# A change to a kernel

A Trainium2 kernel in Tile. Each change is traced through the code before it is run; then its result is given, and at the end why.

## The inputs

From the reference program:

~~~python
D_MODEL = 1024
BATCH = 1
SEQ = 1024
DEPTH = 1
DEC_BATCH = 8
DEC_SEQ = 4
PAST_LEN = 4096
PAGE_SIZE = 128
A_WINDOWS = (128, 512, 2048)
A_DILATIONS = (1, 4, 16)
A_GROUPS = 3
A_HEADS = 8
A_HEAD_DIM = 64
A_WIDTH = A_GROUPS * A_HEADS * A_HEAD_DIM
A_OUT = A_HEADS * A_HEAD_DIM
A_BLOCK = 128
GLA_HEADS = 4
GLA_DK = 128
GLA_DV = 256
GLA_QK = GLA_HEADS * GLA_DK
GLA_V = GLA_HEADS * GLA_DV
GLA_RANK = 16
GLA_NORMALIZER = 16.0
GLA_CHUNK = 64
PEER_HEADS = 8
PEER_NKEYS = 128
PEER_EXPERTS = PEER_NKEYS * PEER_NKEYS
PEER_DQ = 256
PEER_TOPK = 16
PEER_BLOCK = 128
REL_BUCKETS = 32
REL_MAX_DIST = 2048
REL_HEADS = A_GROUPS * A_HEADS
IN_SPLITS = (A_WIDTH, A_WIDTH, A_WIDTH, GLA_QK, GLA_QK, GLA_V, GLA_RANK, GLA_V, D_MODEL, D_MODEL)
IN_WIDTH = 3 * A_WIDTH + 2 * GLA_QK + 2 * GLA_V + GLA_RANK + 2 * D_MODEL
DEEPNORM_ALPHA = (2.0 * DEPTH) ** 0.25
DEEPNORM_BETA = (8.0 * DEPTH) ** -0.25
LN_EPS = 1e-5
NEG_INF = -1e30
kernel_name = 'hybrid_dilated_gla_peer_step'
def setup_inputs(seed: int = 0) -> dict:
    key = jax.random.key(seed)
    ks = jax.random.split(key, 24)
    f32 = jnp.float32
    nrm = lambda k, s: jax.random.normal(k, s, f32)
    wb = [min(w, PAST_LEN) for w in A_WINDOWS]
    return {
        'x_prompt': nrm(ks[0], (BATCH, SEQ, D_MODEL)),
        'x_sample': nrm(ks[1], (DEC_BATCH, DEC_SEQ, D_MODEL)),
        'cache_kv_a1': nrm(ks[2], (DEPTH, DEC_BATCH, wb[0], 2, A_HEADS, A_HEAD_DIM)),
        'cache_kv_a2': nrm(ks[3], (DEPTH, DEC_BATCH, wb[1], 2, A_HEADS, A_HEAD_DIM)),
        'cache_kv_a3': nrm(ks[4], (DEPTH, DEC_BATCH, wb[2], 2, A_HEADS, A_HEAD_DIM)),
        'state_gla': 0.3 * nrm(ks[5], (DEPTH, DEC_BATCH, GLA_HEADS, GLA_DK, GLA_DV)),
        'rel_bias': 0.1 * nrm(ks[6], (REL_BUCKETS, REL_HEADS)),
        'w_in': nrm(ks[7], (DEPTH, D_MODEL, IN_WIDTH)) * D_MODEL ** -0.5,
        'w_gla_gate2': nrm(ks[8], (DEPTH, GLA_RANK, GLA_QK)) * GLA_RANK ** -0.5,
        'b_gla_gate': 0.1 * nrm(ks[9], (DEPTH, GLA_QK)),
        'g_gla_norm': 1.0 + 0.02 * nrm(ks[10], (DEPTH, GLA_V)),
        'w_branch_a': nrm(ks[11], (DEPTH, A_OUT, D_MODEL)) * A_OUT ** -0.5,
        'w_branch_b': nrm(ks[12], (DEPTH, GLA_V, D_MODEL)) * GLA_V ** -0.5,
        'w_out': nrm(ks[13], (DEPTH, D_MODEL, D_MODEL)) * (D_MODEL ** -0.5 * DEEPNORM_BETA),
        'ln1_g': 1.0 + 0.02 * nrm(ks[14], (DEPTH, D_MODEL)),
        'ln1_b': 0.02 * nrm(ks[15], (DEPTH, D_MODEL)),
        'w_peer_query': nrm(ks[16], (DEPTH, D_MODEL, PEER_HEADS * PEER_DQ)) * D_MODEL ** -0.5,
        'peer_sub_keys': nrm(ks[17], (DEPTH, PEER_HEADS, 2, PEER_NKEYS, PEER_DQ // 2)) * (PEER_DQ // 2) ** -0.5,
        'peer_u': nrm(ks[18], (DEPTH, PEER_EXPERTS, D_MODEL)) * D_MODEL ** -0.5,
        'peer_v': nrm(ks[19], (DEPTH, PEER_EXPERTS, D_MODEL)) * (PEER_HEADS ** -0.5 * DEEPNORM_BETA),
        'ln2_g': 1.0 + 0.02 * nrm(ks[20], (DEPTH, D_MODEL)),
        'ln2_b': 0.02 * nrm(ks[21], (DEPTH, D_MODEL)),
    }
def setup_inputs(seed=0):
    import zlib
    import numpy as np
    out = dict(_drawn_inputs(seed))
    spreads = {}
    factors = {'rel_bias': 23.592, 'g_gla_norm': 22.904, 'ln2_g': 8.723, 'ln2_b': 8.1}
    for name, (base, spread) in spreads.items():
        noise = np.random.default_rng([zlib.crc32(name.encode()), seed]).standard_normal(out[name].shape)
        drawn = base * np.exp(spread * noise) if base else spread * noise
        out[name] = __import__('jax').numpy.asarray(drawn.astype(out[name].dtype))
    for name, factor in factors.items():
        out[name] = (out[name] * factor).astype(out[name].dtype)
    return out
~~~

## The kernel

This version passes the check below. Parts that the changes do not touch are left out, as marked.

~~~python
import math
from collections import deque
from contextlib import ExitStack
import numpy as np
import concourse.bass as bass
import concourse.tile as tile
from concourse import mybir
F32 = mybir.dt.float32
F32R = mybir.dt.float32r
I32 = mybir.dt.int32
U32 = mybir.dt.uint32
F16 = mybir.dt.float16
# ... lines 13 to 17 left out
P = 128
T = 512
NS = 32
TW = T + NS
D = 1024
ALPHA = 2.0 ** 0.25
# ... lines 24 to 27 left out
DENSE = ((1, 0), (1, 1), (0, 2), (0, 3))
LATE = 100000
EARLY = 100
MARK = None
DECRATE = 0.35
DECGATE = 0
# ... lines 34 to 39 stand in the diff
LNPOOL = (1, 1)
LNG = ([[0, 1, 2, 3]], [[0, 1, 2, 3, 4]], [[0, 1], [2, 3]])
TKC = 0
TKM = 0
TKA = 1
# ... lines 45 to 53 stand in the diff
AHEAD = 6
class Ctx:
    pass
def tile_hybrid_step(ctx, tc, I, O, dbg=None):
    nc = tc.nc
    dbg = dbg or {}
    V = nc.vector
    cpool = ctx.enter_context(tc.tile_pool(name="cpool", bufs=1))
    sp = ctx.enter_context(tc.tile_pool(name="sp", bufs=1))
    pp = ctx.enter_context(tc.tile_pool(name="pp", bufs=1, space=PSUM))
    dp = ctx.enter_context(tc.tile_pool(name="dp", bufs=1, space=DRAM))
# ... lines 65 to 70 left out
    def nm(s):
        uid[0] += 1
        return f"{s}_{uid[0]}"
    def ps(shape=(P, 512), dt=F32):
        return pp.tile(list(shape), dt, tag="ps", bufs=4, name=nm("ps"))
    def pb(shape=(P, 512), dt=F32):
        return pp.tile(list(shape), dt, tag="pb", bufs=3, name=nm("pb"))
    def pc(shape=(P, 512), dt=F32):
        return pp.tile(list(shape), dt, tag="pc", bufs=1, name=nm("pc"))
    def sb(shape, tag, bufs, dt=F32):
        return sp.tile(list(shape), dt, tag=tag, bufs=bufs, name=nm(tag))
    def page(shape, dt=F32):
        return sb(shape, "pg", 10, dt)
    def t2(shape, dt=F32):
        return sb(shape, "t2", 8, dt)
    def tb(shape, dt=F32):
        return sb(shape, "tb", 9, dt)
    def tq(shape, dt=F32):
        return sb(shape, "tq", 6, dt)
    def const(key, dt=F32):
        t = cpool.tile(list(I[key].shape), dt, name=key, tag=key)
        nc.sync.dma_start(t, I[key])
# ... lines 93 to 97 left out
    def copy_act(out, in_, scale=1.0):
        nc.scalar.activation(out, in_, AF.Copy, scale=scale)
    alt, busy = [0], [False]
    def copy_any(out, in_):
        alt[0] += 1
        if alt[0] % 2 or busy[0]:
            copy_act(out, in_)
        else:
            V.tensor_copy(out, in_)
    def split_into(src, hi, lo, dve=False):
        copy_act(hi, src)
        if dve:
            V.tensor_sub(lo, src, hi)
# ... lines 111 to 117 stand in the diff
        r = load_w_(src, shape, dve)
        tc.cur_priority = keep
        return r
# ... lines 121 to 130 stand in the diff
        return hi, lo
    def mm3(out, lh, ll, rh, rl, first, last):
        nc.tensor.matmul(out, lh, rh, start=first, stop=False)
        nc.tensor.matmul(out, ll, rh, start=False, stop=False)
        nc.tensor.matmul(out, lh, rl, start=False, stop=last)
    def rsqrt(v, n, parts=P, tag="", scale=None):
# ... lines 137 to 140 left out
        if scale:
            V.tensor_scalar(ve[:parts, :n], v, scale, EPS, ALU.mult, ALU.add)
        else:
            V.tensor_scalar(ve[:parts, :n], v, EPS, None, ALU.add)
        V.tensor_scalar(h[:parts, :n], ve[:parts, :n].bitcast(I32), 1, None, ALU.logical_shift_right)
        V.tensor_scalar(r0[:parts, :n], h[:parts, :n], -1.0, RSQRT_MAGIC, ALU.mult, ALU.add)
        r = r0[:parts, :n].bitcast(F32)
        for _ in range(3):
            V.scalar_tensor_tensor(a[:parts, :n], r, -0.5, r, ALU.mult, ALU.mult)
            V.tensor_mul(a[:parts, :n], a[:parts, :n], ve[:parts, :n])
            rn = sb([P, 1 if tag else 8], tag + "nw", 8)
            V.scalar_tensor_tensor(rn[:parts, :n], a[:parts, :n], 1.5, r, ALU.add, ALU.mult)
            r = rn[:parts, :n]
        return r
    def debug(key, ap):
        if key in dbg:
            nc.sync.dma_start(dbg[key], ap)
    lanes = {}
    def lane(key, rate):
        lanes.setdefault(key, [deque(), rate, 0.0])[1] = rate
    def post(key, label, gen):
        lanes[key][0].append((label, gen))
# ... lines 163 to 179 left out
    def drain(key):
        while lanes[key][0]:
            step(lanes[key])
    rv = dp.tile([3, 8, 384], F32, name="rv")
    biasd = dp.tile([3, P, 8, 256], F32, name="biasd")
    def bias_tiles():
        flip = tb([P, P])
        nc.sync.dma_start(flip, I["c_flip"])
        for g in range(3):
            oh = tb([33, 384])
# ... lines 190 to 192 left out
            r_ = tb([8, 384])
            V.tensor_copy(r_, p_[:8, :384])
            nc.sync.dma_start(rv[g], r_)
        for g in range(3):
            for q in range(4):
                yield
                raw = tb([P, 2, 256])
# ... lines 200 to 203 left out
                bt = tb([P, 512])
                copy_act(bt, p_)
                nc.sync.dma_start(biasd[g, :, 2 * q:2 * q + 2].rearrange("p h k -> p (h k)"), bt)
    sgd = dp.tile([2, 8, P, TW], F32, name="sgd")
    kprev = [dp.tile([P, 4, P], F32, name="kprev0")] + [dp.tile([P, 4, T], F32, name=f"kprev{g}") for g in (1, 2)]
    vprev = [dp.tile([P, 1, 512], F32, name="vprev0")] + [dp.tile([P, 4, 512], F32, name=f"vprev{g}") for g in (1, 2)]
    x1d = dp.tile([2 * T + NS, D], F32, name="x1d")
    s_all = sb([P, 32, NS], "cc", 1)
    s_qk, s_gqk = s_all[:, :24], s_all[:, 24:].rearrange("d (a h) t -> d a h t", a=2)
    qd = dp.tile([4, 2, P, 512], F32, name="qd")
# ... lines 214 to 219 stand in the diff
    s_rb = dp.tile([NS, 1024], F32, name="s_rb")
    state = [None] * 4
    def pack_out(dst, g, c0, c1):
        if g == 0:
            return dst[:, c0:c1]
        return dst.rearrange("d (r i) -> d r i", r=4)[:, :, c0 // 4:c1 // 4]
# ... lines 226 to 229 left out
    class XT:
        def __init__(self):
            self.h = [page([P, 4, TW], F32R) for _ in range(2)]
            self.l = [page([P, 4, TW], F32R) for _ in range(2)]
        def __call__(self, k, c0, c1):
            return self.h[k // 4][:, k % 4, c0:c1], self.l[k // 4][:, k % 4, c0:c1]
    def attend(b, g, hp, q, k, vP, ot, stat):
        bias = tb([P, 2, 256])
        nc.sync.dma_start(bias, biasd[g][:, 2 * hp:2 * hp + 2])
        np_ = 0 if b == 0 else 1 if g == 0 else 4
        if np_:
            pk, pv = tb([P, 4, P]), tb([P, 4, P])
            nc.sync.dma_start(pk[:, :np_], kprev[g][:, hp, :np_ * P].rearrange("d (p i) -> d p i", i=P))
            nc.sync.dma_start(pv[:, :np_], vprev[g][:, :np_, hp * P:(hp + 1) * P])
        def keys(p, c):
# ... lines 245 to 256 left out
        for pp in range(2):
            p_ = [pb([P, 2, 256]) for _ in range(2)]
            j0 = []
            for p2 in range(2):
                p = 2 * pp + p2
                j0.append(0 if keys(p, 0) is not None else P)
                for c in range(j0[p2] // P, 2):
                    for r in range(2):
                        rows = slice(64 * r, 64 * r + 64)
                        nc.tensor.matmul(p_[r][:, p2, c * P:(c + 1) * P], q[rows, p * P:(p + 1) * P], keys(p, c)[rows], start=True, stop=True)
            s2 = []
            parts = [(0, 2)] if j0[0] == j0[1] else [(0, 1), (1, 2)]
            for r in range(2):
                h = 2 * hp + r
                s_ = tb([P, 2, 256])
                s2.append(s_)
                for a, e in parts:
                    j = j0[a]
                    if F_TTR:
                        for p2 in range(a, e):
                            V.tensor_tensor_reduce(s_[:, p2, j:], p_[r][:, p2, j:], bias[:, r, j:], 1.0, -3e38, ALU.add, ALU.max, stat[:, 2 * pp + p2, h:h + 1])
# ... lines 278 to 280 left out
                if F_TTR:
                    V.tensor_scalar(stat[:, 2 * pp:2 * pp + 2, h], stat[:, 2 * pp:2 * pp + 2, h], -1.0, None, ALU.mult)
                for p2 in range(2):
                    p, j = 2 * pp + p2, j0[p2]
                    nc.scalar.activation(s_[:, p2, j:], s_[:, p2, j:], AF.Exp, bias=stat[:, p, h:h + 1], accum_out=stat[:, p, 32 + h:33 + h])
            yield
            for p2 in range(2):
                p, c0 = 2 * pp + p2, j0[p2] // P
# ... lines 289 to 306 left out
    def mix(og, stats):
        sm_, sl_ = [], []
        for g in range(3):
# ... lines 310 to 312 left out
            for lst, src in ((sm_, p_[:8]), (sl_, p_[32:40])):
                dst = tb([8, T])
                lst.append(dst)
# ... lines 316 to 319 left out
        mn = tb([8, T])
# ... lines 321 to 333 left out
        e8 = tb([8, 4, P])
# ... lines 335 to 344 left out
    def gla_head(b, h, lat, qe, ke, kd, ebl, vb, on, ss):
# ... lines 346 to 349 left out
        kn = tb([P, 4, P])
        copy_act(kn.rearrange("p i d -> p (i d)"), p_)
# ... lines 352 to 354 left out
        at = tb([P, 4, P])
        V.tensor_tensor(at.bitcast(I32), p_.bitcast(I32), cmask[:, None, :].to_broadcast([P, 4, P]), ALU.bitwise_and)
        yield
        S = state[h]
        for i in range(4):
            v_ = vb[:, i, h2 * 256:(h2 + 1) * 256]
            po = pb()[:, :256]
            if S is None:
                for c in range(2):
                    nc.tensor.matmul(po[c * 64:c * 64 + 64], at[:, i, c * 64:c * 64 + 64], v_, start=True, stop=c == 0)
            else:
                nc.tensor.matmul(po, at[:, i], v_, start=True, stop=False)
            for c in range(2):
                r = slice(c * 64, c * 64 + 64)
# ... lines 369 to 375 stand in the diff
                    nc.tensor.matmul(po[r], qe[:, ci * 64:(ci + 1) * 64], S, start=False, stop=True)
                    V.scalar_tensor_tensor(Sn, S, ebl[:, ci:ci + 1], pS, ALU.mult, ALU.add)
                S = Sn
            o_ = on[:, i, h2 * 256:(h2 + 1) * 256]
            copy_act(o_, po)
            sq = tb([P, 256])
            nc.scalar.activation(sq, o_, AF.Square, accum_out=ss[:, i, h2:h2 + 1])
            yield
        state[h] = S
        if b == 1:
            nc.sync.dma_start(O["st_p"][h], S)
    def gla_norm(j, on, ss, done):
        gn = tb([P, 512])
        nc.sync.dma_start(gn, I["gn"][j * 512:(j + 1) * 512][None, :].to_broadcast([P, 512]))
        ms = sb([P, 8], "ms", 2)
        V.tensor_scalar(ms, ss.rearrange("p i h -> p (i h)"), 1.0 / 256, None, ALU.mult)
        rs = rsqrt(ms, 8)
        for i in range(4):
            for h2 in range(2):
                o_ = on[:, i, h2 * 256:(h2 + 1) * 256]
                V.scalar_tensor_tensor(o_, o_, rs[:, 2 * i + h2:2 * i + h2 + 1], gn[:, h2 * 256:(h2 + 1) * 256], ALU.mult, ALU.mult)
        done.append(j)
        yield
    def rows_of(toks, src, xs, cols=None):
        outs = [(ps() if i < 4 else (pb if busy[0] else pc)())[:m] for i, m in toks]
        for k in range(8):
            tick()
            wh, wl = load_w(src[:, k], [P, 512])
            for p_, (i, m) in zip(outs, toks):
                if i < 4 and cols:
                    h, l = [cols(v, i) for v in xs(k, 0, T)]
                else:
                    h, l = xs(k, i * P, i * P + m)
                mm3(p_, h, l, wh, wl, k == 0, k == 7)
        return outs
    def phase_a(b):
        mark(f"att{b}")
        dec = b == 0
        busy[0] = b == 1
        shapes = lambda d: (TW if d else T, [(0, 256), (256, TW)] if d else [(0, 512)], [(i, P) for i in range(4)] + [(4, NS)] * d)
        W, segs, toks = shapes(dec)
        row0 = lambda i: 2 * T if i == 4 else b * T + i * P
        x = XT()
        for k in range(8):
# ... lines 420 to 427 stand in the diff
                    for (p_, c0, c1) in out:
                        h, l = xs(k, c0, c1)
                        mm3(p_[:width, :c1 - c0], wh[:, k - k0], wl[:, k - k0], h, l, k == 0, k == nk - 1)
            return out
        def proj_T(ci):
            tick()
            tick()
# ... lines 435 to 446 stand in the diff
        og, stats = [], []
        for g in range(3):
            vP = page([P, 4, 512])
            for i, p_ in enumerate(dense_N(I["wN"][g], x, lambda v, i: xcols(v, g, i))):
                if i < 4:
                    copy_any(vP[:, i], p_)
                else:
                    sv_ = t2([NS, 512])
# ... lines 455 to 460 left out
            elif b == 1:
                nc.sync.dma_start(O["v1"] if g else O["v0"], vP if g else vP[:, 3])
            ot = page([P, 4, TW])
            og.append(ot)
            stat = sb([P, 4, 40], "stat", 4)
            stats.append(stat)
            nc.gpsimd.memset(stat, 0.0)
            for hp in range(4):
                qk = []
                for a in range(2):
                    t = t2([P, T])
                    qk.append(t)
                    for (p_, c0, c1) in proj_T(g * 8 + 4 * a + hp):
                        e = min(c1, T)
                        o = pack_out(t, g, c0, e)
                        i_ = nat_in(p_[:, :e - c0], g)
                        if a and not busy[0]:
                            V.tensor_copy(o, i_)
                        else:
                            copy_act(o, i_, 1.0 if a else 0.125)
                        if c1 > T:
                            copy_act(s_qk[:, a * 12 + g * 4 + hp], p_[:, T - c0:c1 - c0], 1.0 if a else 0.125)
# ... lines 483 to 487 left out
                elif b == 1:
                    nc.sync.dma_start(O["kT1"][:, hp] if g else O["kT0"][:, hp], k_ if g else k_[:, 384:512])
                if b == 0 and g == 0 and hp == 0:
                    drain("att")
                post("att", f"satt{b}", attend(b, g, hp, *qk, vP, ot, stat))
# ... lines 493 to 500 stand in the diff
                post("dec", "dec", sample_attention())
            gate(n)
        drain("att")
        debug(f"oa{b}", oa[:, :, :T])
# ... lines 505 to 508 left out
        for (p_, c0, c1) in dense_T(I["wab"], 8, x, 16):
            V.tensor_copy(ab[:16, c0:c1], p_[:16, :c1 - c0])
        lat = page([P, 4, T])
        lad = t2([NS, T]) if dec else None
# ... lines 513 to 515 left out
        for i, m, t, u in las:
            p_ = ps()
# ... lines 518 to 525 left out
        if dec:
            nc.sync.dma_start(s_la, lad)
        ons, normed_ = [], []
        for j in range(2):
            vb = page([P, 4, 512])
            for i, p_ in enumerate(dense_N(I["wN"][3 + j], x)):
                if i < 4:
                    copy_any(vb[:, i], p_)
                else:
                    sv_ = t2([NS, 512])
# ... lines 536 to 538 left out
            ons.append(on)
            ss = sb([P, 4, 2], "ss", 2)
            for h2 in range(2):
                h = 2 * j + h2
                p_b = ps()
# ... lines 544 to 555 left out
                for (p_, c0, c1) in proj_T(24 + h):
                    e = min(c1, T)
                    V.scalar_tensor_tensor(eb[:, c0:e], p_[:, :e - c0], P ** -0.5, eb[:, c0:e], ALU.mult, ALU.mult)
                    if c1 > T:
                        V.tensor_scalar(s_gqk[:, 0, h], p_[:, T - c0:c1 - c0], P ** -0.5, None, ALU.mult)
                for (p_, c0, c1) in proj_T(28 + h):
                    e = min(c1, T)
                    V.tensor_mul(enb[:, c0:e], p_[:, :e - c0], enb[:, c0:e])
                    V.tensor_mul(ekd[:, c0:e], p_[:, :e - c0], ekd[:, c0:e])
                    if c1 > T:
                        V.tensor_copy(s_gqk[:, 1, h], p_[:, T - c0:c1 - c0])
                post("gla", f"lin{b}", gla_head(b, h, lat, eb, enb, ekd, ebl, vb, on, ss))
            post("gla", f"lin{b}", gla_norm(j, on, ss, normed_))
        obp = []
# ... lines 570 to 576 stand in the diff
            outs = dense_N(I["wN"][5 + j], x)
            while j not in normed_:
                step(lanes["gla"])
            on = ons[j]
            for i, p_ in enumerate(outs):
                si = t2([P, 512])
                m = NS if i == 4 else P
                nc.scalar.activation(si[:m], p_, AF.Tanh, scale=0.5)
                if i == 4:
                    V.scalar_tensor_tensor(si[:m], si[:m], 1.0, p_, ALU.add, ALU.mult)
                    nc.gpsimd.tensor_scalar(si[:m], si[:m], 0.5, None, ALU.mult)
                    nc.sync.dma_start(s_rb[:, j * 512:(j + 1) * 512], si[:NS])
                    continue
                V.scalar_tensor_tensor(on[:, i], on[:, i], 0.5, p_, ALU.mult, ALU.mult)
                V.scalar_tensor_tensor(on[:, i], si, 1.0, on[:, i], ALU.add, ALU.mult)
            ob = page([P, 4, TW])
            obp.append(ob)
            for c in range(4):
                p_ = ps()
# ... lines 596 to 600 left out
        if dec:
            rb_done.append(True)
        W, segs, toks = shapes(not dec)
        if not dec:
            copy_act(oa[:, :, T:], oad)
            for j in range(2):
                copy_act(obp[j][:, :, T:], obd[:, j])
        oah = page([P, 4, TW], F32R)
        oal = page([P, 4, TW], F32R)
# ... lines 610 to 622 stand in the diff
        mark(f"mrgB{b}")
        obh, obl = [], []
        for i in range(2):
            obh.append(page([P, 4, TW], F32R))
            obl.append(page([P, 4, TW], F32R))
            for k in range(4):
                split_into(obp[i][:, k, :W], obh[i][:, k, :W], obl[i][:, k, :W], dve=k % 2 == 0)
        mh, ml = [], []
        for c in range(8):
            if c % 4 == 0:
                mh.append(page([P, 4, TW], F32R))
                ml.append(page([P, 4, TW], F32R))
            sg = gate_in(1, c)
            tick()
            for (p_, c0, c1) in dense_T(I["wb"][c], 8, lambda k, c0, c1: (obh[k // 4][:, k % 4, c0:c1], obl[k // 4][:, k % 4, c0:c1])):
                V.tensor_mul(sg[:, c0:c1], sg[:, c0:c1], p_[:, :c1 - c0])
            V.tensor_add(sg[:, :W], sg[:, :W], ma[c // 4][:, c % 4, :W])
            split_into(sg[:, :W], mh[c // 4][:, c % 4, :W], ml[c // 4][:, c % 4, :W], dve=c % 2 == 1)
        mark(f"wout{b}")
        x1 = []
        sums = row_sums(len(toks), toks[-1][1])
        for i, m in toks:
            if i % 2 == 0:
                pg2 = page([P, 2, D])
            x1.append(pg2[:m, i % 2])
            nc.sync.dma_start(x1[i], I["xn"][row0(i):row0(i) + m])
        mx_ = lambda k, c0, c1: (mh[k // 4][:, k % 4, c0:c1], ml[k // 4][:, k % 4, c0:c1])
        for j in range(2):
            for i, p_ in enumerate(dense_N(I["wo"][j], mx_)):
                xx = x1[i][:, j * 512:(j + 1) * 512]
                V.scalar_tensor_tensor(xx, xx, ALPHA, p_, ALU.mult, ALU.add, accum_out=sums[:toks[i][1], i, j:j + 1])
        ln = page([P, 2, D])
        load_norm("ln1", ln[:, 0], ln[:, 1])
        x1T = XT()
        def normed(i):
            m = toks[i][1]
            nc.sync.dma_start(x1d[row0(i):row0(i) + m], x1[i])
            for hf in range(2):
                p_ = ps()
                for k4 in range(4):
                    k = hf * 4 + k4
                    nc.tensor.transpose(p_[:, k4 * P:k4 * P + m], x1[i][:, k * P:(k + 1) * P], ident[:m, :m])
                src = p_.rearrange("d (k i) -> d k i", k=4)[:, :, :m]
                h_ = x1T.h[hf][:, :, i * P:i * P + m]
                copy_act(h_, src)
                V.tensor_sub(x1T.l[hf][:, :, i * P:i * P + m], src, h_)
        layer_norm(x1, sums, ln[:, 0], ln[:, 1], [m for _, m in toks], LNG[b], each=normed)
        if dec:
            drain("dec")
            r_ = sb([P, 2, 1024], "cc", 1, F16)
# ... lines 673 to 676 left out
        return x1T
    def query(b, plan, x1T, hold):
        mark(f"query{b}")
        if not hold:
            hold += [page([P, 16, P]), page([P, 4, 2, 8, 2, 16])]
            nc.sync.dma_start(hold[0], I["subk"])
        toks = [(i, NS if i == 4 else P) for i in plan]
        best = {}
        for i in plan:
            v = sb([P, 2, 2, 2, 16], "b5", 1) if i == 4 else hold[1][:, i]
            q_ = sb([P, 2, 8], "qvar", 9)
            best[i] = (v[:, 0], v[:, 1].bitcast(U32), q_[:, 0], q_[:, 1])
        qd_ = t2([P, 512]) if 4 in plan else None
        for j in range(4):
            outs = rows_of(toks, I["wq"][j], x1T)
            for p_, (i, m) in zip(outs, toks):
                ready = []
                key, after = plan[i]
                if i == 4:
                    rows = slice(32 * j, 32 * j + 32)
                    means(qd_[rows], p_, best[i][2][rows, 0:2])
                    if j == 3:
                        post("top", f"scor{b}", scores(None, qd_, hold[0], best[i], ready, pb if b else pc))
                        post("top", f"scor{b}", ranks(0, best[i], ready))
                        after(i, best[i])
# ... lines 702 to 708 stand in the diff
                post("top", f"scor{b}", scores(j, qn, hold[0], best[i], ready, pb if b else pc))
                post("rest" if key == "rest" else "top", f"scor{b}", ranks(j, best[i], ready))
                if j == 3:
                    after(i, best[i])
    def means(qn, p_, s_):
        for h2 in range(2):
            c = slice(h2 * 256, (h2 + 1) * 256)
            nc.scalar.activation(qn[:, c], p_[:, c], AF.Copy, accum_out=s_[:, h2:h2 + 1])
    def scores(j, qn, subk, best, ready, pq):
# ... lines 718 to 720 left out
        if qn.space == DRAM:
            src, qn = qn, tq([P, 512])
            nc.sync.dma_start(qn, src)
        V.tensor_scalar(mu, qs[:, h0:h0 + 2], -1.0 / 256, None, ALU.mult)
# ... lines 725 to 727 left out
        qt = tq([P, 4, P])
        for h2 in range(2):
            nc.scalar.activation(qt[:, 2 * h2:2 * h2 + 2], qn[:, h2 * 256:(h2 + 1) * 256].rearrange("p (a b) -> p a b", a=2),
                                 AF.Square, accum_out=qq[:, h0 + h2:h0 + h2 + 1])
# ... lines 732 to 734 left out
        copy_act(qt, p_.rearrange("d (c i) -> d c i", c=4))
        p_ = pq()
        for c in range(4):
            if j is not None:
                nc.tensor.matmul(p_[:, c * P:(c + 1) * P], qt[:, c], subk[:, 4 * j + c], start=True, stop=True)
                continue
            for jj in range(4):
                r = slice(32 * jj, 32 * jj + 32)
                nc.tensor.matmul(p_[r, c * P:(c + 1) * P], qt[:, c, r], subk[:, 4 * jj + c], start=True, stop=True)
        copy_act(qn, p_)
        ready.append(qn)
# ... lines 746 to 761 left out
    def load_norm(key, lg, lb):
        nc.sync.dma_start(lg, I[key + "_g"][None, :].to_broadcast([lg.shape[0], D]))
        nc.sync.dma_start(lb, I[key + "_b"][None, :].to_broadcast([lg.shape[0], D]))
    def row_sums(n, m, tag=""):
        t = sb([P, n, 2], tag + "lsum", 1)
        if m < P:
            nc.gpsimd.memset(t, 0.0)
        return t
    def layer_norm(xs, sums, lg, lb, m, groups, tag="", each=None):
        st = sb([P, 3, len(xs)], tag + "lst", 1)
        if min(m) < P:
            nc.gpsimd.memset(st, 0.0)
        for g in groups:
            a, e = g[0], g[-1] + 1
            M = max(m[a:e])
            for i in g:
                V.tensor_scalar(st[:m[i], 0, i:i + 1], sums[:m[i], i, 0:1], sums[:m[i], i, 1:2], -1.0 / D, ALU.add, ALU.mult)
                for h in range(2):
                    junk = sb([P, D], "gr", 4)[:, :512] if tag else ps()
                    nc.scalar.activation(junk[:m[i]], xs[i][:, h * 512:(h + 1) * 512], AF.Square, bias=st[:m[i], 0, i:i + 1],
                                         accum_out=st[:m[i], 1 + h, i:i + 1])
# ... lines 783 to 792 left out
    def topk(best, nh, out):
        v, ix, _, qq = best
# ... lines 795 to 797 left out
        for c0, r0, nr, n in ((0, 0, 1, 16), (16, 1, 3, 8), (40, 4, 4, 4), (56, 8, 8, 1)):
# ... lines 799 to 836 left out
        gate = sb([P, nh, 16], "gate", 5)
# ... lines 838 to 842 left out
        V.reduce_sum(sm, gate, axis=AX.X)
# ... lines 844 to 849 left out
    def sample_attention():
        for hf in range(2):
            st = sb([P, 16], "s_st", 2)
            pr = tq([P, 3, 160])
            for g in range(3):
# ... lines 855 to 870 left out
                for b4 in range(4):
# ... lines 872 to 874 left out
                    for s in range(1 if g == 0 else 4):
                        kt = tq([P, 4, P])
                        nc.sync.dma_start(kt, I["kc0"][b] if g == 0 else I[f"kc{g}"][b, s])
                        kts.append(kt)
# ... lines 879 to 886 left out
                for b4 in range(4):
                    V.scalar_tensor_tensor(w_[:, :P], p_[:, b4], own[:, b4:b4 + 1], w_[:, :P], ALU.mult, ALU.add)
                V.reduce_max(st[:, g:g + 1], w_, axis=AX.X, negate=True)
                nc.scalar.activation(w_, w_, AF.Exp, bias=st[:, g:g + 1], accum_out=st[:, 3 + g:4 + g])
# ... lines 891 to 899 left out
            vn = tq([96, 512])
# ... lines 901 to 903 left out
            prn = tq([P, 3, NS])
            for g in range(3):
                V.tensor_scalar(pr[:, g, :P], pr[:, g, :P], st[:, 7 + g:8 + g], None, ALU.mult)
                V.tensor_scalar(prn[:, g], pr[:, g, P:160], st[:, 7 + g:8 + g], None, ALU.mult)
                nc.tensor.transpose(p_[:, g], pr[:, g, :P], ident)
            nc.tensor.transpose(p_[:96, 3], prn.rearrange("p g k -> p (g k)"), ident)
            tT = tq([P, 4, P])
            V.tensor_copy(tT[:, :3], p_[:, :3])
            copy_act(tT[:96, 3], p_[:96, 3])
# ... lines 913 to 915 left out
            om = tq([P, 512])
# ... lines 917 to 919 left out
            for b4 in range(4):
# ... lines 921 to 923 left out
                vt = tq([P, 512])
                nc.sync.dma_start(vt, I["cache1"][b, :, 1])
                nc.tensor.matmul(p_, tT[:, 0], vt, start=True, stop=False)
                for g in (1, 2):
                    vts = []
                    for s in range(4):
                        vt = tq([P, 512])
                        nc.sync.dma_start(vt, I[f"cache{g + 1}"][b].rearrange("(i r) c d -> r i c d", r=DIL[g])[s, :, 1])
                        vts.append(vt)
                    for s in range(4):
                        nc.tensor.matmul(p_[32 * s:32 * s + 32], tT[:, g, 32 * s:32 * s + 32], vts[s], start=False, stop=g == 2)
                om = tq([P, 512])
                V.tensor_mul(om, p_, hm)
                for hp in range(4):
# ... lines 938 to 945 stand in the diff
        for h in range(4):
# ... lines 947 to 953 stand in the diff
        nc.scalar.activation(ee[:, 2], ee[:, 2], AF.Exp)
        nc.scalar.activation(bl, bl, AF.Exp)
        f_ = lambda t: t.rearrange("d h b s -> d (h b s)")
        qv, kv = (s_gqk[:, i].rearrange("d h t -> d (h t)") for i in range(2))
        V.tensor_mul(f_(ee[:, 0]), f_(ee[:, 0]), qv)
        V.tensor_mul(f_(ee[:, 1]), f_(ee[:, 1]), kv)
        V.tensor_mul(f_(ee[:, 2]), f_(ee[:, 2]), kv)
        e3 = ee.rearrange("d e h b s -> d e h (b s)")
        nc.gpsimd.memset(qz, 0.0)
        V.tensor_copy(qz.rearrange("d (h b x) -> d h b x", h=4, x=36)[:, :, :, 0:4], ee[:, 0])
        qz = qz.rearrange("d (h y) -> d h y", h=4)
# ... lines 965 to 985 stand in the diff
                nc.tensor.matmul(po[32 * h:32 * h + 32], qz[:, h, b * 32:b * 32 + 32], Ss[h // 2][:, h % 2], start=False, stop=b == 7)
            for i in range(2):
                p_ = pb([P, 2, 256])
                for h2 in range(2):
                    h = 2 * i + h2
                    nc.tensor.matmul(p_[:, h2], km[:, h * P:(h + 1) * P], vb[:, h * 256:(h + 1) * 256], start=True, stop=True)
                for h2 in range(2):
                    h = 2 * i + h2
                    V.scalar_tensor_tensor(Ss[i][:, h2], Ss[i][:, h2], bl[:, h, b:b + 1], p_[:, h2], ALU.mult, ALU.add)
# ... lines 995 to 1005 stand in the diff
        V.tensor_scalar(ss[:, 0:1], ss[:, 0:1], 1.0 / 256, None, ALU.mult)
        rs = rsqrt(ss[:, 0:1], 1)
        V.scalar_tensor_tensor(o_, o_, rs[:, 0:1], gn, ALU.mult, ALU.mult)
        V.tensor_mul(o_, o_, rb)
        p_ = pb([P, 2, P])
        for c in range(2):
            nc.tensor.transpose(p_[:, c], o_[:, c * P:(c + 1) * P], ident)
# ... lines 1013 to 1015 left out
    finish = []
    def peer_gather(ei, gate, tok0):
        mark("gather")
        x1 = sb([P, D], "x1g", 1)
        decode = tok0 == 2 * T
        n = 32 if decode else P
        if decode:
            for r in range(4):
                nc.sync.dma_start(x1[32 * r:32 * r + 32], x1d[tok0:])
        else:
            nc.sync.dma_start(x1, x1d[tok0:tok0 + P])
        act = sb([P, n], "act", 2)
        for j in range(n):
            yield
            if j == 8 and finish:
                finish.pop()()
            u = sb([P, D], "gr", 4)
            nc.gpsimd.indirect_dma_start(out=u, out_offset=None, in_=I["pu"], in_offset=bass.IndirectOffsetOnAxis(ap=ei[:, j:j + 1], axis=0))
            V.scalar_tensor_tensor(u, u, 1.0, x1, ALU.mult, ALU.mult, accum_out=act[:, j:j + 1])
# ... lines 1035 to 1063 stand in the diff
        nc.sync.dma_start(O["y"][tok0:tok0 + m], acc[:m])
    Gd = dp.tile([32, P, P, 16], F32, name="Gd")
    def gate_matrix(slot, res, pq):
        e1, e2, _, gate = res
        pt = pq([P, 3, P])
        for k, t in enumerate((e1, e2, gate)):
            nc.tensor.transpose(pt[:, k], t, ident)
        eT = sb([P, 2, P], "eT", 1, F16)
        copy_act(eT, pt[:, :2])
        gT = tq([P, P])
# ... lines 1074 to 1078 left out
        if "act" in OL[slot < 2]:
            copy_act(gl_, gp[:, 1])
        for n0 in range(0, P, 16):
            gs = page([P, P, 16])
            for n1 in (0, 8):
                bc = lambda t: t[:, None, n0 + n1:n0 + n1 + 8].to_broadcast([P, P, 8])
                o1, oh, ol = ((tb if F_QD and slot < 2 else tq)([P, P, 8], F16) for _ in range(3))
# ... lines 1086 to 1091 left out
                else:
                    last.append((V if how == "dve" else nc.gpsimd).tensor_mul(ol, oh, bc(gp[:, 1])))
                V.tensor_mul(oh, oh, bc(gp[:, 0]))
                for q in range(2):
# ... lines 1096 to 1100 left out
                    copy_act(gs[:, :, n1 + 4 * q:n1 + 4 * q + 4].rearrange("p e n -> p n e"), p_, 1.0 / 32768.0)
            nc.sync.dma_start(Gd[slot * 8 + n0 // 16], gs)
            yield
    def x1_column(x1T, i, tok0):
        t = [t2([P, 512]) for _ in range(2)]
        for hf in range(2):
            nc.sync.dma_start(t[hf], x1d[tok0:tok0 + P, hf * 512:(hf + 1) * 512])
        for hf in range(2):
            p_ = ps([P, 4, P])
            for k in range(4):
                nc.tensor.transpose(p_[:, k], t[hf][:, k * P:(k + 1) * P], ident)
            h_ = x1T.h[hf][:, :, i * P:(i + 1) * P]
            copy_act(h_, p_)
            V.tensor_sub(x1T.l[hf][:, :, i * P:(i + 1) * P], p_, h_)
    def peer_dense(x1T, toks):
        mark("dense")
        acc, acc2 = [], [tb([P, T]) for _ in range(2)]
        vrows = I["pv"].rearrange("(a b) d -> b a d", b=P)
        G, ws, vs, gls = None, {}, {}, {}
        def hidden(e):
            p_ = ps()
            for k0 in (0, 4):
                wh, wl = load_w(I["uT"][e][:, k0:k0 + 4], [P, 4, P])
                for k in range(4):
                    h, l = x1T(k0 + k, 0, T)
# ... lines 1126 to 1130 left out
                st = sb([P, 512], "wst", 3)
# ... lines 1132 to 1139 left out
        def weights(e):
            gl = gls.pop(e)
            g3 = gl.rearrange("p (g n) -> p g n", n=16)
            for hf in range(2):
                c = slice(16 * hf, 16 * hf + 16)
                V.tensor_mul(g3[:, c], g3[:, c], G[hf][:, :, e % 8, :])
            wh, wl = tq([P, T], F32R), tq([P, T], F32R)
            split_into(gl, wh, wl, dve=True)
            return wh, wl
        def out(p_, d, es, first, last):
            for e in es:
                v, (wh, wl) = vs[e], ws[e]
                c = slice(d * P, (d + 1) * P)
# ... lines 1153 to 1155 left out
        for e in range(P):
            for _ in range(RESTEPS):
                step(lanes["rest"])
            if e % 8 == 0:
                G = [page([P, 16, 8, 16]) for _ in range(2)]
# ... lines 1161 to 1166 left out
            for d in range(6):
                if e == 0:
                    acc.append((pb, pb, pb, pc, ps, ps)[d]())
                out(acc[d], d, [e], e == 0, e == P - 1)
            if e % 2:
                for d in (6, 7):
                    t = ps()
# ... lines 1174 to 1178 left out
        o = [page([P, 4, T]) for _ in range(2)]
        for d in range(6):
            copy_any(o[d // 4][:, d % 4], acc[d])
        od = lambda d: o[d // 4][:, d % 4] if d < 6 else acc2[d - 6]
        ln = page([P, 2, D])
        load_norm("ln2", ln[:, 0], ln[:, 1])
        xs = []
        sums = row_sums(4, P)
        for i, tok0 in enumerate(toks):
            if i % 2 == 0:
                pg2 = page([P, 2, D])
            xx = pg2[:, i % 2]
            xs.append(xx)
            nc.sync.dma_start(xx, x1d[tok0:tok0 + P])
            for hf in range(2):
                t = ps([P, 4, P])
                for d4 in range(4):
                    nc.tensor.transpose(t[:, d4], od(4 * hf + d4)[:, i * P:(i + 1) * P], ident)
                c = slice(hf * 512, (hf + 1) * 512)
                V.scalar_tensor_tensor(xx[:, c], xx[:, c], ALPHA, t.rearrange("p a b -> p (a b)"), ALU.mult, ALU.add, accum_out=sums[:, i, hf:hf + 1])
        layer_norm(xs, sums, ln[:, 0], ln[:, 1], [P] * 4, LNG[2], each=lambda i: nc.sync.dma_start(O["y"][toks[i]:toks[i] + P], xs[i]))
# ... lines 1200 to 1203 left out
    consts = {}
    tri4 = const("c_tri4")
    cm4 = const("c_cm4", I32)
    bm = const("c_bm")
    for c in range(1, 4):
# ... lines 1209 to 1215 stand in the diff
    paused, last = [], []
    def advance(gen, n=1000):
        keep, here_ = tc.cur_priority, here[0]
        mark("gather")
        tc.cur_priority = keep + LATE
        for _ in zip(range(n), gen):
# ... lines 1222 to 1224 left out
    def resume():
        for gen in paused:
            if PAUSE < 64:
                with tc.issue_after(last[-1].ins):
# ... lines 1229 to 1231 left out
    def gathers(i, b, out):
# ... lines 1233 to 1235 left out
        if i == 4:
            advance(gen, PAUSE)
            paused.append(gen)
        else:
            advance(gen)
        if b and i == 3:
            finish.pop()()
        yield
    lane("rest", RESTR)
    for b in range(2):
        lane("top", TOPA[b])
        x1T = phase_a(b)
        lane("top", TOPQ[b])
        hold, res = [], {i: [] for i in range(5)}
        slot = {i: s for s, (c, i) in enumerate(DENSE) if c == b}
        def to_gather(i, best, key):
            post(key, "topk", topk(best, 2 if i == 4 else 8, res[i]))
            post(key, "gather", gathers(i, b, res[i]))
        def to_dense(i, best, key):
            post("top", "topk", topk(best, 8, res[i]))
            if b:
                post("top", "G", gate_matrix(slot[i], res[i], pb))
        plan = {}
        for i in (4, 0, 1, 2, 3):
# ... lines 1260 to 1276 stand in the diff
        if b == 0:
            x1_column(x1T, s, i * P)
    peer_dense(x1T, [b * T + i * P for b, i in DENSE])
def rel_bucket(dist):
# ... lines 1281 to 1284 left out
def constants():
# ... lines 1286 to 1300 left out
    same = (i[:, None] // 64) == (i[None, :] // 64)
# ... lines 1302 to 1307 left out
    j = np.arange(NS)
    same = (j[:, None] // 4) == (j[None, :] // 4)
# ... lines 1310 to 1340 left out
def layout(x_prompt, x_sample, cache_kv_a1, cache_kv_a2, cache_kv_a3, state_gla, rel_bias, w_in, w_gla_gate2,
# ... lines 1342 to 1344 left out
    xp, xs = x_prompt[0], x_sample.reshape(NS, D)
# ... lines 1346 to 1393 left out
    new_p.append(kv(np.concatenate([unpack(nat(k)) for k in r["kT2"]]), r["v2"].reshape(2 * T, 512)))
# ... lines 1395 to 1404 left out
def kernel(**inputs):
# ... lines 1406 to 1410 left out
    I = {k: nc.dram_tensor(k, v.shape, mybir.dt.from_np(v.dtype), kind="ExternalInput").ap() for k, v in a.items()}
    O = {k: nc.dram_tensor("o_" + k, s, F32, kind="ExternalOutput").ap() for k, s in OUTS.items()}
# ... lines 1413 to 1415 left out
    return assemble({k: res["o_" + k] for k in OUTS})
~~~

## The check

Each version is built for the chip and then run in the instruction-level simulator with its race detector on. The run must end, and the outputs must be finite and agree with the reference within bounds. A version can fail by a data race, a semaphore race, a deadlock, NaN or inf, wrong values, a read of memory that it has not written, or a refusal by the build. The simulator fills memory that was never written with NaN and refuses most reads of bytes that still belong to an earlier tile. Tile gives a tile its slot at its first write; tiles of one tag take their slots in the order in which the code first writes them, while other ready work may be reordered; a deadlock over slots is found when the kernel is built.

## Change 1, to the kernel above

~~~diff
--- before.py
+++ after.py
@@ -34,6 +34,7 @@
 ATTR = (0.6, 0.6)
 GLAR = (0.8, 0.8)
 GSPLIT = (12, 14)
+NI = (0, 0)
 OL = (("pool", "pool"), ("pool", "pool"))
 F_TTR = 1
 F_OT = 1
@@ -45,9 +46,15 @@
 F_QD = 1
 F_AH = 1
 F_ADD = 1
+CRATE = 1.6
+SGTB = 1
+F_QD0 = 1
+HUSH = 1
+QG = ([0], [1, 2, 3])
+CROWS = 62
 RESTEPS = 2
 RESTR = 0.2
-MERGE = 1
+QG1 = ([4, 0, 1, 2, 3],)
 PAUSE = 10
 TOPA = (0, 0.55)
 TOPQ = (0.75, 0.75)
@@ -111,7 +118,7 @@
         else:
             nc.gpsimd.tensor_sub(lo, src, hi)
     copies = []
-    loads = [0]
+    due, hush = [0.0], [False]
     def load_w(src, shape, dve=False):
         keep = tc.cur_priority
         tc.cur_priority = keep - EARLY
@@ -121,10 +128,12 @@
     def load_w_(src, shape, dve=False):
         st = sb(shape, "wst", 3)
         ld = nc.sync.dma_start(st, src)
-        loads[0] += 1
-        if copies and loads[0] % 3 == 0:
-            with tc.issue_after(ld.ins):
-                nc.sync.dma_start(*copies.pop(0))
+        due[0] += CRATE
+        for _ in range(2):
+            if copies and not hush[0] and due[0] >= 1:
+                due[0] -= 1
+                with tc.issue_after(ld.ins):
+                    nc.sync.dma_start(*copies.pop(0))
         hi = sb(shape, "wh", 4, F32R)
         lo = sb(shape, "wl", 4, F32R)
         split_into(st, hi, lo, dve)
@@ -214,6 +223,7 @@
     oad = sb([P, 4, NS], "oad", 1)
     obd = sb([P, 2, 4, NS], "obd", 1)
     rb_done = []
+    sgs_ = sb([P, max(1, min(NI)), NS], "sgs", 1)
     s_v = dp.tile([NS, 1536], F32, name="s_v")
     s_la = dp.tile([NS, 512], F32, name="s_la")
     s_vb = dp.tile([NS, 1024], F32, name="s_vb")
@@ -369,7 +379,7 @@
                 ci = 2 * i + c
                 pS = pb()[:, :256]
                 nc.tensor.matmul(pS, kn[r, i], v_[r], start=True, stop=True)
-                Sn = sb([P, 256], "S", 5)
+                Sn = sb([P, 256], "S", 4)
                 if S is None:
                     V.tensor_copy(Sn, pS)
                 else:
@@ -420,8 +430,9 @@
             st = t2([P, TW])
             nc.sync.dma_start(st[:, :W], I[f"xT{b}"][:, k])
             split_into(st[:, :W], *x(k, 0, W), dve=k % 2 == 0)
+        W0, segs0 = W, segs
         def dense_T(src, nk, xs, width=P):
-            out = [(ps(), c0, c1) for (c0, c1) in segs]
+            out = [(ps(), c0, c1) for (c0, c1) in (segs0 if xs is x else segs)]
             for k0 in range(0, nk, 4):
                 wh, wl = load_w(src[:, k0:k0 + 4], [P, 4, width])
                 for k in range(k0, k0 + 4):
@@ -435,12 +446,15 @@
             return dense_T(I["wT"][ci], 8, x)
         def dense_N(src, xs, cols=None):
             return rows_of(toks, src, xs, cols)
-        def gate(n):
+        def sigmoid(n):
             sg = t2([P, TW])
             for (p_, c0, c1) in proj_T(32 + n):
                 nc.scalar.activation(sg[:, c0:c1], p_[:, :c1 - c0], AF.Tanh, scale=0.5)
-            nc.gpsimd.tensor_scalar(sg[:, :W], sg[:, :W], 0.5, 0.5, ALU.mult, ALU.add)
-            nc.sync.dma_start(sgd[n // 8, n % 8, :, :W], sg[:, :W])
+            nc.gpsimd.tensor_scalar(sg[:, :W0], sg[:, :W0], 0.5, 0.5, ALU.mult, ALU.add)
+            return sg
+        def gate(n):
+            nc.sync.dma_start(sgd[n // 8, n % 8, :, :W0], sigmoid(n)[:, :W0])
+        gates = list(range(NI[b], 16))
         lane("att", ATTR[b])
         if b == 0:
             post("att", "bias", bias_tiles())
@@ -493,8 +507,8 @@
         post("att", f"satt{b}", mix(og, stats))
         oa = og[0]
         mark(f"gate{b}")
-        for n in range(GSPLIT[b]):
-            if dec and n == DECGATE:
+        for n in gates[:GSPLIT[b]]:
+            if dec and n == gates[DECGATE]:
                 nc.sync.dma_start(O["kTs"], s_qk[:, 12:])
                 nc.sync.dma_start(O["vs"], s_v)
                 lane("dec", DECRATE)
@@ -570,7 +584,7 @@
         if dec:
             post("dec", "sgla", sample_gla())
         mark(f"gate{b}")
-        for n in range(GSPLIT[b], 16):
+        for n in gates[GSPLIT[b]:]:
             gate(n)
         mark(f"gla{b}")
         for j in range(2):
@@ -610,13 +624,19 @@
         for k in range(4):
             split_into(oa[:, k, :W], oah[:, k, :W], oal[:, k, :W], dve=k % 2 == 0)
         ma = [page([P, 4, TW]) for _ in range(2)]
-        sgs = {}
         def gate_in(a, c):
             sg = t2([P, TW])
             nc.sync.dma_start(sg[:, :W], sgd[a, c, :, :W])
             return sg
         for c in range(8):
-            sg = gate_in(0, c)
+            if c >= NI[b]:
+                sg = gate_in(0, c)
+            else:
+                sg = sigmoid(c)
+                if dec:
+                    copy_act(sgs_[:, c], sg[:, T:])
+                else:
+                    copy_act(sg[:, T:], sgs_[:, c])
             tick()
             for (p_, c0, c1) in dense_T(I["wa"][c], 4, lambda k, c0, c1: (oah[:, k, c0:c1], oal[:, k, c0:c1])):
                 V.tensor_mul(ma[c // 4][:, c % 4, c0:c1], sg[:, c0:c1], p_[:, :c1 - c0])
@@ -702,7 +722,7 @@
                     continue
                 qn = (tb if key == "rest" and not F_QD else t2)([P, 512])
                 means(qn, p_, best[i][2][:, 2 * j:2 * j + 2])
-                if b == 0 and key == "dense" or F_QD and key == "rest":
+                if b == 0 and key == "dense" and F_QD0 or F_QD and key == "rest":
                     dst = qd[j, i - 2]
                     nc.sync.dma_start(dst, qn)
                     qn = dst
@@ -938,8 +958,9 @@
                     nc.tensor.matmul(po[:, hp, 4 * b4:4 * b4 + 4], om[:, hp * P:(hp + 1) * P], sel[:, b4], start=False, stop=b4 == 3 and hp == 3)
             V.tensor_copy(oad[:, :, 16 * hf:16 * hf + 16], po)
     def sample_gla():
+        sq_ = tb if SGTB else tq
         pg2 = page([P, 2176])
-        la, vb, qz = tq([NS, T]), pg2[:NS, 1152:], pg2[:, :1152]
+        la, vb, qz = sq_([NS, T]), pg2[:NS, 1152:], pg2[:, :1152]
         nc.sync.dma_start(la, s_la)
         nc.sync.dma_start(vb, s_vb)
         p_ = pb([P, 4, 8, 4])
@@ -947,7 +968,7 @@
             nc.tensor.matmul(p_[:, h], la[:, h * P:(h + 1) * P], tri4, start=True, stop=True)
         bl = sb([P, 4, 8], "s_bl", 1)
         V.tensor_copy(bl, p_[:, :, :, 3])
-        ee = tq([P, 3, 4, 8, 4])
+        ee = sq_([P, 3, 4, 8, 4])
         V.tensor_sub(ee[:, 2], bl[:, :, :, None].to_broadcast([P, 4, 8, 4]), p_)
         nc.scalar.activation(ee[:, 0], p_, AF.Exp)
         nc.scalar.activation(ee[:, 1], p_, AF.Exp, scale=-1.0)
@@ -965,21 +986,21 @@
         p_ = pb([NS, 4, NS])
         for h in range(4):
             nc.tensor.matmul(p_[:, h], e3[:, 1, h], e3[:, 0, h], start=True, stop=True)
-        at = tq([NS, 4, NS])
+        at = sq_([NS, 4, NS])
         V.tensor_tensor(at.bitcast(I32), p_.bitcast(I32), cm4[:, None, :].to_broadcast([NS, 4, NS]), ALU.bitwise_and)
         p_ = pb([NS, 4, P])
         for h in range(4):
             nc.tensor.transpose(p_[:, h], e3[:, 2, h], ident)
-        kn = tq([NS, 512])
+        kn = sq_([NS, 512])
         copy_act(kn, p_.rearrange("t h d -> t (h d)"))
         po = pb()[:, :256]
         for h in range(4):
             nc.tensor.matmul(po[32 * h:32 * h + 32], at[:, h], vb[:, h * 256:(h + 1) * 256], start=True, stop=False)
         for b in range(8):
             yield
-            km = tq([NS, 512])
+            km = sq_([NS, 512])
             V.tensor_scalar(km, kn, bm[:, b:b + 1], None, ALU.mult)
-            Ss = [tq([P, 2, 256]) for _ in range(2)]
+            Ss = [sq_([P, 2, 256]) for _ in range(2)]
             for i in range(2):
                 nc.sync.dma_start(Ss[i], I["state"][b, 2 * i:2 * i + 2].rearrange("h k v -> k h v"))
             for h in range(4):
@@ -995,11 +1016,11 @@
                 nc.sync.dma_start(O["st_s"][b, 2 * i:2 * i + 2].rearrange("h k v -> k h v"), Ss[i])
         while not rb_done:
             yield
-        rb, gn = tq([P, 256]), tq([P, 256])
+        rb, gn = sq_([P, 256]), sq_([P, 256])
         for h in range(4):
             nc.sync.dma_start(rb[32 * h:32 * h + 32], s_rb[:, h * 256:(h + 1) * 256])
             nc.sync.dma_start(gn[32 * h:32 * h + 32], I["gn"][h * 256:(h + 1) * 256][None, :].to_broadcast([NS, 256]))
-        o_, sq = tq([P, 256]), tq([P, 256])
+        o_, sq = sq_([P, 256]), sq_([P, 256])
         ss = sb([P, 8], "ms", 2)
         copy_act(o_, po)
         nc.scalar.activation(sq, o_, AF.Square, accum_out=ss[:, 0:1])
@@ -1035,29 +1056,26 @@
         nc.scalar.activation(act, act, AF.Gelu)
         V.tensor_mul(act, act, gate)
         acc = sb([P, D], "acc", 1)
+        m = NS if decode else P
+        if decode:
+            nc.gpsimd.memset(acc, 0.0)
+        copy_act(acc[:m], x1[:m], ALPHA)
+        sums = row_sums(1, m, "g")
+        nc.gpsimd.memset(sums, 0.0)
         for j in range(n):
             yield
             u = sb([P, D], "gr", 4)
             nc.gpsimd.indirect_dma_start(out=u, out_offset=None, in_=I["pv"], in_offset=bass.IndirectOffsetOnAxis(ap=ei[:, j:j + 1], axis=0))
-            if j == 0:
-                V.tensor_scalar(acc, u, act[:, 0:1], None, ALU.mult)
-            else:
-                V.scalar_tensor_tensor(acc, u, act[:, j:j + 1], acc, ALU.mult, ALU.add)
-        finish.append(lambda: gathered(acc, tok0))
-    def gathered(acc, tok0):
+            V.scalar_tensor_tensor(acc, u, act[:, j:j + 1], acc, ALU.mult, ALU.add, accum_out=None if j < n - 1 or decode else sums[:, 0, 0:1])
+        finish.append(lambda: gathered(acc, sums, tok0))
+    def gathered(acc, sums, tok0):
         decode = tok0 == 2 * T
         m = NS if decode else P
-        x1 = sb([P, D], "gr", 4)
-        nc.sync.dma_start(x1[:m], x1d[tok0:tok0 + m])
-        sums = row_sums(1, m, "g")
         if decode:
             for r in range(1, 4):
                 t = sb([P, D], "gr", 4)[:NS]
                 copy_act(t, acc[32 * r:32 * r + 32])
-                V.tensor_add(acc[:NS], acc[:NS], t)
-        for h in range(2):
-            c = slice(h * 512, (h + 1) * 512)
-            V.scalar_tensor_tensor(acc[:m, c], x1[:m, c], ALPHA, acc[:m, c], ALU.mult, ALU.add, accum_out=sums[:m, 0, h:h + 1])
+                V.scalar_tensor_tensor(acc[:NS], t, 1.0, acc[:NS], ALU.mult, ALU.add, accum_out=None if r < 3 else sums[:NS, 0, 0:1])
         lg, lb = sb([P, D], "gr", 4), sb([P, D], "gr", 4)
         load_norm("ln2", lg[:m], lb[:m])
         layer_norm([acc[:m]], sums, lg, lb, [m], [[0]], "g")
@@ -1209,7 +1227,7 @@
         for b in range(8):
             src, dst = I[f"cache{c}"][b, 4:], O[f"old{c}"][b]
             n = src.shape[0]
-            k = max(1, n // 250)
+            k = max(1, n // CROWS)
             for q in range(k):
                 r = slice(n * q // k, n * (q + 1) // k)
                 copies.append((dst[r], src[r]))
@@ -1260,17 +1278,16 @@
             if b or i < 4:
                 key, f = ("dense", to_dense) if i in slot else ("rest" if b and i < 4 else "top", to_gather)
                 plan[i] = key, lambda i, best, f=f, key=key: f(i, best, key)
-        part = lambda keys: {i: p for i, p in plan.items() if p[0] in keys}
         if b == 0:
-            query(b, part(("top",)), x1T, hold)
-            query(b, part(("dense",)), x1T, hold)
+            for n, g in enumerate(QG):
+                hush[0] = n < HUSH
+                query(b, {i: plan[i] for i in g}, x1T, hold)
+            hush[0] = False
             for i in slot:
                 post("top", "G", gate_matrix(slot[i], res[i], pc))
-        elif MERGE:
-            query(b, plan, x1T, hold)
         else:
-            query(b, part(("dense",)), x1T, hold)
-            query(b, part(("rest",)), x1T, hold)
+            for g in QG1:
+                query(b, {i: plan[i] for i in g}, x1T, hold)
     drain("top")
     resume()
     for s, (b, i) in enumerate(DENSE):
~~~

### Trace

1. The diff, hunk by hunk.
 - Constants: `NI`, `CRATE`, `SGTB`, `F_QD0`, `HUSH`, `QG`, `QG1` and `CROWS` arrive; `MERGE` goes.
 - `load_w_`: a credit `due` replaces the counter `loads`; up to two cache copies follow each weight load.
 - `sgs_`: new tile `[P, 1, NS]`, tag "sgs", one buffer.
 - `gla_head`: tag "S" goes from 5 buffers to 4.
 - `dense_T`: `segs0` when `xs is x`, else `segs`.
 - `gate` is split into `sigmoid` and the store to `sgd`; the list `gates` replaces two ranges.
 - Branch merge: `c >= NI[b]` chooses between `gate_in` and `sigmoid`.
 - `query`: `F_QD0` is added to the spill test.
 - `sample_gla`: its tiles move from tag "tq" (6) to tag "tb" (9).
 - `peer_gather`/`gathered`: `acc` starts from ALPHA times x1, row sums come from the last accumulation, and the x1 reload goes.
 - Cache copies are cut by `CROWS`; the query grouping follows `QG`/`QG1`.

2. Copies. `due[0] += CRATE` adds 1.6 per load and each copy takes 1. First load: 1.6, one copy, 0.6 left. Second: 2.2, two copies, 0.2 left. While `hush[0]` is set no copy is issued and credit builds up, still capped at two per load by `range(2)`. Copied row counts `n` are 124, 508 and 2044, so k is 2, 8 and 32, and 8 × 42 = 336 copies exist. Slices `n * q // k` to `n * (q + 1) // k` tile the rows with no gap. Could copies be left over? `peer_dense` alone makes at least 256 loads (two per `hidden(e)`, 128 values of `e`), and `phase_a` hundreds more. This closes.

3. Tag "S". The lines are `state = [None] * 4` outside the phases, then in `gla_head` `S = state[h]`, `Sn = sb([P, 256], "S", 4)`, `S = Sn`, and at the end `state[h] = S`. Question: how many tiles of the tag are alive together?
 - Phase 0, head 0: chunk ci=0 has `S is None`, so `V.tensor_copy(Sn, pS)` takes slot 1. Chunk ci=1 runs `V.scalar_tensor_tensor(Sn, S, ebl[:, ci:ci + 1], pS, ...)`, which reads the old tile while first writing the new one: two slots. The old one then frees. After ci=7 one tile remains as `state[0]`.
 - Head 1 peaks at 3 and leaves 2. Head 2 peaks at 4 and leaves 3.
 - Head 3: `state[0]`, `state[1]` and `state[2]` hold three slots. ci=0 takes the fourth by `tensor_copy`. ci=1 needs a slot for `Sn` while S is still an input of the same instruction: a fifth.

4. Can one of the four be freed before that write? Question: is `state[0]` dead after phase 0? The main loop is `for b in range(2)` with `phase_a(b)`, and `gla_head(1, 0, ...)` starts with `S = state[h]`, then reads it in `nc.tensor.matmul(po[r], qe[...], S, ...)` and in the update. So the last readers of `state[0]`, `state[1]` and `state[2]` lie in phase 1. The release of a tile depends on all its accessors.

5. Could phase 1 head 0 run early and free `state[0]`? Its update first writes a further tile of tag "S", and first writes of one tag follow code order. Phase 0 posts heads 0 to 3 to the one deque of lane "gla", and `while j not in normed_: step(lanes["gla"])` forces heads 2 and 3 before `phase_a(0)` ends. Phase 1's write therefore comes behind head 3's write at ci=1.

6. Could the fourth slot, head 3's own S, be freed? Its readers include `scalar_tensor_tensor(Sn, S, ...)` itself, the instruction waiting for the slot. It cannot complete before it starts. No printed line makes `Sn` alias S: `sb` calls `sp.tile` afresh each time. The wait closes on itself regardless of timing. Even had phase 0 gone through, phase 1 head 0 would hold four states and want a fifth. The old 5 is exactly the peak.

7. `sample_gla` on tag "tb". Sizes: `ee` is 384 floats, the others at most 512 floats, and "tb" already holds 512-float tiles, so slots do not grow. Live counts: `la`, `ee`, `at` and `kn` at the start; in the loop `kn`, `km` and two `Ss`. Only `kn` lives across the loop's yields. `gla_head` holds `kn` and `at`, briefly `sq`. That stays below 9. `mix`, the largest user, is drained by `drain("att")` before `post("dec", "sgla", sample_gla())`. This closes.

8. Gates. `NI` is (0, 0), so `gates` is 0..15, `gates[:GSPLIT[b]]` and `gates[GSPLIT[b]:]` match the old ranges, and `c >= 0` is always true; `sgs_` is neither written nor read. `W0` equals W when the gates run, and `segs0` equals `segs` for projections from x made before the swap. Later calls pass lambdas, so they take the new `segs`. Clean.

9. Gather. Is `acc` written before the first accumulate? For decode a memset covers 128 rows and `copy_act(acc[:m], x1[:m], ALPHA)` rows 0 to 31, so ALPHA·x1 is counted once across the four row groups. For prompt tiles `m` is P. `sums` is zeroed; its column 0 is written by j = n-1 or by r = 3, and column 1 stays 0, which `layer_norm` adds harmlessly. The `glsum` tile has one buffer; the earlier `finish` runs at j == 8 of the next gather's first loop, before the next `row_sums`. In decode, `t` and `acc[:NS]` both start at partition 0. Closed.

10. Queries. Phase 0's plan has keys 0 to 3, and `QG` covers [0] and [1, 2, 3]; `outs` uses at most three "ps" tiles of four. Phase 1's plan has five keys and `QG1` lists them all, as the merged query did. `F_QD0` is 1, so `qd[j, i-2]` is used for i = 2 and 3 as before. Nothing fails here.

11. Weighing. Only the "S" count fails: five tiles must be alive and four slots exist, on every schedule, in phase 0 head 3 at its second chunk. The forecast is a deadlock over slots found when the kernel is built.

Verdict before the run: it deadlocks (chance of passing: 3 in 100).

### Result

The version deadlocked.

~~~text
DeadlockException: Deadlock detected!
Tile glsum_2577_13543 (needed by I-13544, InstMemset from kernel.py::1064) is waiting for a slot of tag 'glsum' of pool 'sp' (bufs=1); all of that tag's slots are held by glsum_1939_10282.
Tile cc_1620_8852 (needed by I-8853, InstDMACopy from kernel.py::693) is waiting for a slot of tag 'cc' of pool 'sp' (bufs=1); all of that tag's slots are held by cc_1_84.
Tile S_1135_6414 (needed by I-6416, InstTensorScalarPtr from kernel.py::387) is waiting for a slot of tag 'S' of pool 'sp' (bufs=4); all of that tag's slots are held by S_1106_6239, S_1133_6410, S_919_5408, S_987_5685.
Tile tq_1188_6673 (needed by I-6674, InstDMACopy from kernel.py::897) is waiting for a slot of tag 'tq' of pool 'sp' (bufs=6); all of that tag's slots are held by tq_1041_5908, tq_1153_6518, tq_1155_6529, tq_1156_6533, tq_1186_6669, tq_1187_6671.
Tile pb_1140_6427 (needed by I-6428, InstMatmult from kernel.py::381) is waiting for a slot of tag 'pb' of pool 'pp' (bufs=3); all of that tag's slots are held by pb_1134_6412, pb_1137_6420, pb_1138_6422.
Tile wh_1325_7448 (needed by I-7450, InstActivation from kernel.py::106) is waiting for a slot of tag 'wh' of pool 'sp' (bufs=4); all of that tag's slots are held by wh_1301_7330, wh_1306_7353, wh_1315_7401, wh_1320_7424.
Tile wst_1343_7546 (needed by I-7547, InstDMACopy from kernel.py::130) is waiting for a slot of tag 'wst' of pool 'sp' (bufs=3); all of that tag's slots are held by wst_1324_7444, wst_1333_7499, wst_1338_7523.
Tile t2_1317_7418 (needed by I-7419, InstDMACopy from kernel.py::629) is waiting for a slot of tag 't2' of pool 'sp' (bufs=8); all of that tag's slots are held by t2_1058_6012, t2_1280_7241, t2_1281_7245, t2_1282_7249, t2_1283_7253, t2_1294_7299, t2_1303_7347, t2_1308_7370.
If the tiles on a line above must be live at the same time, raise bufs= for their tag or give some of them another tag.
[cut]
~~~

## Trying a fix

Steps 3 to 6 hold. `S_1135_6414`, first written by the update at line 387, waits while four tiles hold all 4 slots of tag 'S'. It needs the fifth slot those steps count. The shortened 'cc', 'pb', 't2' and 'glsum' lines show waits that likely follow from it.

~~~diff
--- before.py
+++ after.py
@@ -224,5 +224,5 @@
     obd = sb([P, 2, 4, NS], "obd", 1)
     rb_done = []
-    sgs_ = sb([P, max(1, min(NI)), NS], "sgs", 1)
+    sgs_ = sb([P, max(1, min(NI)), NS], "sgs", 1) if max(NI) else None
     s_v = dp.tile([NS, 1536], F32, name="s_v")
     s_la = dp.tile([NS, 512], F32, name="s_la")
@@ -380,5 +380,5 @@
                 pS = pb()[:, :256]
                 nc.tensor.matmul(pS, kn[r, i], v_[r], start=True, stop=True)
-                Sn = sb([P, 256], "S", 4)
+                Sn = sb([P, 256], "S", 5)
                 if S is None:
                     V.tensor_copy(Sn, pS)
~~~

Five slots cover three other head states plus the old and new state of one update, in both phases. The fifth costs 1024 bytes per partition; not making `sgs_` while `NI` is (0, 0) saves its 128, so these two tags take what the passing kernel gave them. The main risk is a hidden second fault: `sample_gla` on 'tb', the regrouped queries on 't2', or the one 'glsum' buffer. Their live counts look sufficient. Chance of passing: 80 in 100.

The patched version passed the check.

The run confirms that five slots end the deadlock and that the other waits in the message were no second fault; the patched version was not run on a chip. The patch cures the fault and gives up the smaller "S" tag. No run tested the `sgs_` hunk alone, so its need is unproven. `max(1, min(NI))` also needs mending before unequal `NI` values are used: the phase with the larger count would use columns of `sgs_` that the other phase does not use, and those from `max(1, min(NI))` on lie outside the tile.

## Why change 1 failed

To avoid a deadlock, a tag needs, at each first write of a new tile, a slot for every earlier tile with a use that cannot finish before that write, plus one for the new tile. An update that reads its old tile while first writing the new one needs both. This follows from the code's lifetimes and from Tile's slot allocation, in which a release waits for all accessors. Before the change, these lines were protected by a buffer count of exactly the peak.

On a chip. The build stops while the instructions are being ordered, so no program exists and nothing reaches a chip.

The trace in hindsight. Steps 3 to 6 decided it, and they hold. Step 2's closing of the copy backlog rests partly on left-out lines of `peer_dense`, where `hidden(e)` is called. Step 7's live count passes over left-out lines of `gla_head`. The patched version keeps `CRATE`, `SGTB`, `CROWS`, `QG` and the gather rewrite, so its pass settles the doubts of steps 2, 7, 9 and 10 for the simulator.

To carry over. When a change lowers a tag's buffer count or makes its tiles live longer, count the tiles that must be live together at each first write. Here these are the states kept for other heads, across heads and phases, and the old and new tile of an update that reads one while first writing the other.
